# A change to a kernel

A Trainium2 kernel in Tile. Each change is traced through the code before it is run; then its result is given, and at the end why.

## The inputs

From the reference program:

~~~python
D_MODEL = 1024
BATCH = 1
SEQ = 256
DEPTH = 2
HEAD_DIM = 64
N_HEADS_MOBA = 6
N_HEADS_MLA = 4
N_HEADS_FOX = 6
MOBA_BLOCK = 256
MOBA_TOPK = 3
MOBA_Q_BLOCK = 32
Q_BLOCK = 128
MLA_Q_RANK = 256
MLA_KV_RANK = 128
MLA_NOPE_DIM = 64
MLA_ROPE_DIM = 32
MLA_V_DIM = 64
MLA_QK_DIM = MLA_NOPE_DIM + MLA_ROPE_DIM
ROPE_THETA = 10000.0
T5_BUCKETS = 32
T5_MAX_DIST = 1024
D_FF = 2816
CONV_WIDTH = 3
NORM_EPS = 1e-6
NEG_INF = -1e30
W_MOBA = N_HEADS_MOBA * HEAD_DIM
W_MLA = N_HEADS_MLA * MLA_V_DIM
W_FOX = N_HEADS_FOX * HEAD_DIM
MIX_WIDTH = W_MOBA + W_MLA + W_FOX
PROJ_SIZES = (W_MOBA, W_MOBA, W_MOBA, MLA_Q_RANK, MLA_KV_RANK, MLA_ROPE_DIM, W_FOX, W_FOX, W_FOX, N_HEADS_FOX)
PROJ_COLS = sum(PROJ_SIZES)
kernel_name = "hymba_moba_mla_fox_convffn"
_drawn_inputs = setup_inputs
def setup_inputs(seed: int = 0) -> dict:
    key = jax.random.key(seed)
    ks = jax.random.split(key, 20)
    f32 = jnp.float32
    def nrm(k, shape, fan_in):
        return jax.random.normal(k, shape, f32) * (fan_in ** -0.5)
    def gain(k, shape):
        return 1.0 + 0.1 * jax.random.normal(k, shape, f32)
    L = DEPTH
    return {
        "x": jax.random.normal(ks[0], (BATCH, SEQ, D_MODEL), f32),
        "rel_bias": 0.5 * jax.random.normal(ks[1], (T5_BUCKETS, N_HEADS_MOBA), f32),
        "ln_mix_pre": gain(ks[2], (L, D_MODEL)),
        "ln_mix_post": gain(ks[3], (L, D_MODEL)),
        "ln_ffn_pre": gain(ks[4], (L, D_MODEL)),
        "ln_ffn_post": gain(ks[5], (L, D_MODEL)),
        "w_in": nrm(ks[6], (L, D_MODEL, PROJ_COLS), D_MODEL),
        "b_f": 2.0 + 0.5 * jax.random.normal(ks[7], (L, N_HEADS_FOX), f32),
        "q_norm": gain(ks[8], (L, MLA_Q_RANK)),
        "kv_norm": gain(ks[9], (L, MLA_KV_RANK)),
        "w_uq": nrm(ks[10], (L, MLA_Q_RANK, N_HEADS_MLA * MLA_QK_DIM), MLA_Q_RANK),
        "w_ukv": nrm(ks[11], (L, MLA_KV_RANK, N_HEADS_MLA * (MLA_NOPE_DIM + MLA_V_DIM)), MLA_KV_RANK),
        "w_o": nrm(ks[12], (L, MIX_WIDTH, D_MODEL), MIX_WIDTH),
        "w_up": nrm(ks[13], (L, D_MODEL, 2 * D_FF), D_MODEL),
        "conv_w": nrm(ks[14], (L, CONV_WIDTH, 2 * D_FF), CONV_WIDTH),
        "conv_b": 0.01 * jax.random.normal(ks[15], (L, 2 * D_FF), f32),
        "w_down": nrm(ks[16], (L, D_FF, D_MODEL), D_FF),
    }
def setup_inputs(seed=0):
    import zlib
    import numpy as np
    out = dict(_drawn_inputs(seed))
    spreads = {}
    factors = {'conv_b': 4.448}
    for name, (base, spread) in spreads.items():
        noise = np.random.default_rng([zlib.crc32(name.encode()), seed]).standard_normal(out[name].shape)
        drawn = base * np.exp(spread * noise) if base else spread * noise
        out[name] = __import__('jax').numpy.asarray(drawn.astype(out[name].dtype))
    for name, factor in factors.items():
        out[name] = (out[name] * factor).astype(out[name].dtype)
    return out
~~~

## The kernel

This version passes the check below.

~~~python
import math
from contextlib import ExitStack
import numpy as np
import concourse.bass as bass
import concourse.tile as tile
from concourse import mybir
from concourse._compat import with_exitstack
F32 = mybir.dt.float32
F32R = mybir.dt.float32r
AF = mybir.ActivationFunctionType
ALU = mybir.AluOpType
AX = mybir.AxisListType
D = 1024
S = 256
L = 2
HA, HB, HC = 6, 4, 6
PCOLS = 2726
FF = 2816
NJ = FF // 128
EXP_SET, GELU_SET = "natural_log_exp_and_others", "gelu_apprx_tanh_and_others"
NI = NJ // 2
AHEAD = 6
WBUFS = 8
RBUFS = 5
SKEW = 4
EPS = 1e-6
NEG = -1e30
QK = 96
C_U, C_M, C_R = 0, 128, 384
C_W = C_R + 2 * 96
def _consts():
    d = np.zeros((128, 256 + C_W), np.float32)
    c = d[:, 256:]
    p = np.arange(128)
    d[p, p] = 1.0
    c[:, C_U:C_U + 128] = (p[:, None] <= p[None, :])
    d[p, 128 + 127 - p] = 1.0
    j = np.arange(256)
    c[:, C_M:C_M + 256] = np.where(j[None, :] <= p[:, None] + 128, 0.0, NEG)
    inv = (np.float32(10000.0) ** (-np.arange(16, dtype=np.float32) / np.float32(16))).astype(np.float32)
    ang = np.arange(S, dtype=np.float32)[:, None] * inv[None, :]
    cos, sin = np.cos(ang).astype(np.float32), np.sin(ang).astype(np.float32)
    s = np.float32(QK ** -0.5)
    for t in range(2):
        r = slice(t * 128, (t + 1) * 128)
        tab = np.concatenate([cos[r], cos[r], sin[r], cos[r] * s, cos[r] * s, sin[r] * s], axis=1)
        c[:, C_R + t * 96:C_R + (t + 1) * 96] = tab
    n = np.arange(S)
    large = 16 + (np.log(np.maximum(n, 1).astype(np.float32) / np.float32(16))
                  / np.float32(math.log(64)) * np.float32(16)).astype(np.int32)
    bucket = np.where(n < 16, n, np.minimum(large, 31))
    oh = np.zeros((32, 256), np.float32)
    oh[bucket[255 - n], n] = 1.0
    return d, oh
@with_exitstack
def kernel_body(ctx: ExitStack, tc: tile.TileContext, x, rel_bias, ln_mix_pre, ln_mix_post,
                             ln_ffn_pre, ln_ffn_post, w_in, b_f, q_norm, kv_norm, w_uq, w_ukv, w_o,
                             w_up, conv_w, conv_b, w_down, cst_d, oh_d, out):
    nc = tc.nc
    pool = lambda n, b, **k: ctx.enter_context(tc.tile_pool(name=n, bufs=b, **k))
    const = pool("const", 1)
    raw = pool("raw", RBUFS)
    wpool = pool("wpool", WBUFS)
    xtp = pool("xtp", 2)
    q4 = pool("q4", 7)
    lay = pool("lay", 1)
    work = pool("work", 2)
    small = pool("small", 4)
    wk_p = pool("wkp", 8, space=bass.MemoryType.PSUM)
    drm = pool("drm", 1, space=bass.MemoryType.DRAM)
    def wk():
        return wk_p.tile([128, 512], F32, name="wk")
    def acc():
        return [wk(), wk()]
    def t2(shape, dt=F32):
        return work.tile(shape, dt, name="t2", bufs=4)
    def bcast(ap, n):
        return bass.AP(tensor=ap.tensor, offset=ap.offset, ap=[[0, 128], [1, n]])
    def feat_pair():
        xx = xtp.tile([128, 8, 2, S], F32R, name="xx")
        return xx[:, :, 0, :], xx[:, :, 1, :]
    def both(ah, k):
        a = ah[:, k, :]
        p = [list(v) for v in a.ap]
        p[-1][1] = 2 * S
        return bass.AP(tensor=a.tensor, offset=a.offset, ap=p)
    def tok(t):
        return slice(t * 128, t * 128 + 128)
    xt = [const.tile([128, D], F32, name=f"x{t}") for t in range(2)]
    x_v = x.rearrange("b (t p) d -> (b t) p d", p=128)
    cst = const.tile([128, C_W], F32, name="cst")
    ident = const.tile([128, 128], F32, name="ident")
    def gain(ap):
        g = lay.tile([128, D], F32, name="gain", bufs=2)
        nc.sync.dma_start(g, bcast(ap, D))
        return g
    ctx.enter_context(tc.manual_schedule())
    g0 = work.tile([128, D], F32, name="g0", tag="scr", bufs=2)
    nc.gpsimd.memset(g0, 0.0)
    oh = work.tile([32, 256 + HA], F32, name="oh", tag="pr", bufs=4)
    for c in (slice(0, 512), slice(512, 1024)):
        nc.sync.dma_start(xt[0][:, c], x_v[0][:, c])
    nc.scalar.dma_start(ident, cst_d[:, 0:128])
    nc.scalar.dma_start(g0[0:1, :], ln_mix_pre[0:1])
    ones = work.tile([128, 128], F32, name="ones", tag="pr", bufs=4)
    nc.vector.memset(ones, 0.0)
    nc.vector.memset(ones[0:1, :], 1.0)
    warm = t2([128, 512])
    nc.vector.memset(warm, 0.0)
    mhalf = const.tile([128, 1], F32, name="mhalf")
    nc.vector.memset(mhalf, -0.5)
    epsb = const.tile([128, 1], F32, name="epsb")
    nc.vector.memset(epsb, EPS)
    umat = cst[:, C_U:C_U + 128]
    onec = const.tile([128, 1], F32, name="onec")
    nc.vector.memset(onec, 1.0)
    onem = onec.to_broadcast([128, 128])
    mask = cst[:, C_M:C_M + 256]
    wps = wk()
    nc.tensor.matmul(wps, ones, warm, start=True, stop=True)
    gps0 = acc()
    for i in range(2):
        nc.tensor.matmul(gps0[i], ones, g0[:, 512 * i:512 * i + 512], start=True, stop=True)
    def plan():
        for l in range(L):
            wi = w_in[l].rearrange("(k p) c -> p k c", p=128)
            def nat_slabs(nm, c0, n):
                for h in range(4):
                    yield (l, nm, h), (wi[:, 2 * h:2 * h + 2, c0:c0 + n], (2, n))
            def qk_slabs(nm, c0):
                for i in range(6):
                    k = 4 * (i % 2)
                    yield (l, nm, i), (wi[:, k:k + 4, c0 + 256 * (i // 2):c0 + 256 * (i // 2) + 256], (4, 256))
            yield from nat_slabs("c", 1152, 416)
            yield from nat_slabs("v", 768, 384)
            qa_ = list(qk_slabs("qa", 0))
            yield from qa_[:2]
            yield (l, "uq", 0), (w_uq[l].rearrange("(k p) c -> p k c", p=128), (2, 384))
            yield (l, "uk", 0), (w_ukv[l], (512,))
            yield from qa_[2:]
            yield from nat_slabs("f", 2336, 390)
            yield from qk_slabs("qc", 1568)
            wo = w_o[l].rearrange("(k p) c -> k p c", p=128)
            for i in range(8):
                yield (l, "o", i), (wo[i], (1024,))
            wu = w_up[l].rearrange("(k p) c -> p k c", p=128)
            wd = w_down[l].rearrange("(k p) c -> k p c", p=128)
            for i in range(NI + 1):
                if i < 2:
                    for h in range(4):
                        yield (l, "gu", 4 * i + h), ([wu[:, 2 * h:2 * h + 2, c0 + 256 * i:c0 + 256 * i + 256]
                                                      for c0 in (0, FF)], (2, 2, 256))
                elif i < NI:
                    for nm, c0 in (("g", 0), ("u", FF)):
                        for h in range(2):
                            yield (l, nm, 2 * i + h), (wu[:, 4 * h:4 * h + 4, c0 + 256 * i:c0 + 256 * i + 256],
                                                       (4, 256))
                if i:
                    for a in range(2):
                        yield (l, "d", 2 * i - 2 + a), (wd[2 * i - 2 + a], (1024,))
    slabs = list(plan())
    index = {k: i for i, (k, _) in enumerate(slabs)}
    loaded = {}
    nxt = [0]
    staged = []
    nxd = [0]
    done = [0]
    left = [{"d": 4}.get(k[1], 2) for k, _ in slabs]
    hold = [False]
    def shaped(t, shp):
        v = t[:, :int(np.prod(shp))]
        if len(shp) == 3:
            return v.rearrange("p (a g b) -> p a g b", g=shp[1], b=shp[2])
        return v if len(shp) == 1 else v.rearrange("p (a b) -> p a b", b=shp[-1])
    def fetch(upto=10 ** 6, eng=None):
        while nxd[0] < min(nxt[0] + RBUFS, len(slabs), upto):
            _, (src, shp) = slabs[nxd[0]]
            nxd[0] += 1
            st = raw.tile([128, 1024], F32, name="st")
            if len(shp) == 3:
                for g in range(2):
                    nc.sync.dma_start(shaped(st, shp)[:, :, g, :], src[g])
            else:
                (eng or nc.sync).dma_start(shaped(st, shp), src)
            staged.append(st)
    lows = []
    def hi_next():
        key, (_, shp) = slabs[nxt[0]]
        nxt[0] += 1
        n = int(np.prod(shp))
        st = staged.pop(0)
        h = wpool.tile([128, 1024], F32R, name="wh")
        lo = wpool.tile([128, 1024], F32R, name="wl")
        nc.scalar.activation(h[:, :n], st[:, :n], AF.Copy)
        lows.append((h, lo, st, n))
        loaded[key] = (shaped(h, shp), shaped(lo, shp))
    def lo_next():
        if lows:
            h, lo, st, n = lows.pop(0)
            nc.vector.tensor_tensor(lo[:, :n], st[:, :n], h[:, :n].bitcast(F32), op=ALU.subtract)
    def split_next():
        hi_next()
        lo_next()
    def split_last():
        hi_next()
        lo_next()
    def convert(upto):
        fetch()
        while lows:
            lo_next()
        while nxt[0] <= min(upto, len(slabs) - 1) and nxt[0] - done[0] < WBUFS:
            split_next()
            fetch()
    def slab(key):
        i = index[key]
        convert(i if hold[0] else i + AHEAD)
        assert key in loaded, key
        left[i] -= 1
        done[0] += left[i] == 0
        return loaded[key]
    def mm3(o, stat, mov, start, stop):
        nc.tensor.matmul(o, stat[0], mov[0], start=start, stop=False)
        nc.tensor.matmul(o, stat[0], mov[1], start=False, stop=False)
        nc.tensor.matmul(o, stat[1], mov[0], start=False, stop=stop)
    def mm3s(o, pairs, start, stop):
        n = len(pairs)
        for i, (stat, mov) in enumerate(pairs):
            nc.tensor.matmul(o, stat[0], mov[0], start=start and i == 0, stop=False)
            nc.tensor.matmul(o, stat[0], mov[1], start=False, stop=False)
        for i, (stat, mov) in enumerate(pairs):
            nc.tensor.matmul(o, stat[1], mov[0], start=False, stop=stop and i == n - 1)
    def split(src, dh, dl):
        nc.scalar.activation(dh, src, AF.Copy)
        nc.vector.tensor_tensor(dl, src, dh.bitcast(F32), op=ALU.subtract)
    def rstd(ms):
        r = small.tile([128, 1], F32, name="r")
        nc.gpsimd.tensor_tensor(r, ms, epsb, op=ALU.add)
        nc.gpsimd.tensor_tensor(r, r, mhalf, op=ALU.pow)
        return r
    HALF = (slice(0, 512), slice(512, 1024))
    def rstd2(src, then=None):
        junk = work.tile([128, 512], mybir.dt.bfloat16, name="junk", bufs=1)
        ms = small.tile([128, 2], F32, name="ms")
        r = small.tile([128, 2], F32, name="r")
        for i in range(2):
            nc.scalar.activation(junk, src[i], AF.Square, scale=1.0 / 32, accum_out=ms[:, i:i + 1])
            if i == 0 and then is not None:
                then()
        def fin():
            nc.gpsimd.tensor_tensor(r[:, 0:1], ms[:, 0:1], epsb, op=ALU.add)
            nc.gpsimd.tensor_tensor(r[:, 1:2], r[:, 0:1], ms[:, 1:2], op=ALU.add)
            nc.gpsimd.tensor_tensor(r[:, 0:1], r[:, 1:2], mhalf, op=ALU.pow)
            return r[:, 0:1]
        return fin
    def scr():
        return work.tile([128, D], F32, name="scr", bufs=2)
    def prenorm(t, g, then=None, mid=None):
        fin = rstd2([xt[t][:, c] for c in HALF], then)
        if mid is not None:
            mid()
        r = fin()
        hn = scr()
        for i in range(2):
            nc.vector.scalar_tensor_tensor(hn[:, HALF[i]], xt[t][:, HALF[i]], r, g[i], op0=ALU.mult, op1=ALU.mult)
        return hn
    def to_feat(t, hn, xh, xl):
        for q in range(2):
            ps = wk().rearrange("p (c f) -> p c f", c=4)
            for c in range(4):
                nc.tensor.transpose(ps[:, c, :], hn[:, (4 * q + c) * 128:(4 * q + c + 1) * 128], ident)
            s = (slice(None), slice(4 * q, 4 * q + 4), tok(t))
            split(ps, xh[s], xl[s])
    def postnorm(t, a, g, dst=None, mid=None):
        fin = rstd2(a)
        y = scr()
        for i in (0, 1):
            nc.vector.tensor_tensor(y[:, HALF[i]], a[i], g[:, HALF[i]], op=ALU.mult)
        if mid is not None:
            mid()
        r = fin()
        for c in HALF:
            nc.vector.scalar_tensor_tensor(xt[t][:, c], y[:, c], r, xt[t][:, c], op0=ALU.mult, op1=ALU.add)
            if dst is not None:
                nc.sync.dma_start(dst[:, c], xt[t][:, c])
    def halves(g):
        return [g[:, c] for c in HALF]
    wbias = const.tile([128, HA, S], F32, name="wbias")
    hk = []
    def bias_loads():
        nc.gpsimd.dma_start(oh[:, :256], oh_d)
        nc.gpsimd.dma_start(oh[:, 256:], rel_bias)
    def bias_start():
        ps = wk()
        nc.tensor.matmul(ps[:HA, :256], oh[:, 256:], oh[:, :256], start=True, stop=True)
        rr = work.tile([HA, 384], F32, name="rr", tag="pr", bufs=4)
        nc.vector.memset(rr[:, 256:], NEG)
        nc.vector.tensor_copy(rr[:, :256], ps[:HA, :256])
        sd = drm.tile([HA, 384], F32, name="sd")
        nc.gpsimd.dma_start(sd, rr)
        jm = work.tile([128, 128], F32, name="jm", tag="pr", bufs=4)
        nc.gpsimd.dma_start(jm, cst_d[:, 128:256])
        hk.append(xtp.tile([128, HA, S], F32, name="hk", tag="xx"))
        nc.gpsimd.dma_start(hk[0], bass.AP(tensor=sd.tensor, offset=sd.offset, ap=[[1, 128], [384, HA], [1, S]]))
        hk.append(jm)
    def bias_end():
        for i in range(3):
            ps = wk()
            nc.tensor.matmul(ps, hk[1], hk[0][:, 2 * i:2 * i + 2, :].rearrange("p a b -> p (a b)"),
                             start=True, stop=True)
            nc.scalar.activation(wbias[:, 2 * i:2 * i + 2, :].rearrange("p a b -> p (a b)"), ps, AF.Copy)
    act_set = nc.scalar.preload_act_table_set
    out_v = out.rearrange("b (t p) d -> (b t) p d", p=128)
    identr = const.tile([6, 6], F32R, name="identr")
    hn_next = [None, None]
    for l in range(L):
        lc = lay.tile([128, 390], F32, name="lc")
        if l == 0:
            xh, xl = feat_pair()
        else:
            xh, xl = nx
        vs = [q4.tile([128, 1024], F32, name="q4") for _ in range(2)]
        qs = [q4.tile([128, 4, S], F32, name="q4") for _ in range(2)]
        def vtile(kind, t, h):
            if kind == "a":
                return vs[0][:, t * 384 + h * 64:t * 384 + h * 64 + 64]
            if kind == "c":
                return vs[1][:, t * 384 + h * 64:t * 384 + h * 64 + 64]
            return vs[t][:, 768 + h * 64:768 + h * 64 + 64]
        def feat(i):
            return qs[i // 4][:, i % 4, :]
        def nat_piece(ps, nm, t, n, h):
            wh, wl = slab((l, nm, h))
            mm3s(ps[:, :n], [((xh[:, 2 * h + k, tok(t)], xl[:, 2 * h + k, tok(t)]), (wh[:, k, :], wl[:, k, :]))
                             for k in range(2)], h == 0, h == 3)
        def nat(nm, t, n):
            ps = wk()
            for h in range(4):
                nat_piece(ps, nm, t, n, h)
            return ps
        cT_ = lay.tile([128, 2, 3, S], F32R, name="cT", tag="b6")
        cT = [cT_[:, 0], cT_[:, 1]]
        kr = lay.tile([128, 2, 32], F32, name="kr")
        sp = lay.tile([128, 2, 6], F32, name="sp")
        def rope(dst, src, tab, nh):
            cs = tab[:, None, 0:32].to_broadcast([128, nh, 32])
            sn = tab[:, None, 32:48].to_broadcast([128, nh, 16])
            a = work.tile([128, 2, HB, 32], F32, name="rp", tag="junk", bufs=1)[:, :, :nh, :]
            nc.vector.tensor_tensor(a[:, 1, :, 0:16], src[:, :, 16:32], sn, op=ALU.mult)
            nc.vector.tensor_tensor(a[:, 1, :, 16:32], src[:, :, 0:16], sn, op=ALU.mult)
            nc.vector.tensor_tensor(a[:, 0], src, cs, op=ALU.mult)
            nc.vector.tensor_tensor(dst[:, :, 0:16], a[:, 0, :, 0:16], a[:, 1, :, 0:16], op=ALU.subtract)
            nc.vector.tensor_tensor(dst[:, :, 16:32], a[:, 0, :, 16:32], a[:, 1, :, 16:32], op=ALU.add)
        def c_norm(t, ps):
            sq = t2([128, 384])
            cn = t2([128, 384])
            for o, n in ((0, 256), (256, 128)):
                ms = small.tile([128, 1], F32, name="ms")
                nc.scalar.activation(sq[:, o:o + n], ps[:, o:o + n], AF.Square, scale=n ** -0.5, accum_out=ms)
                r = rstd(ms)
                nc.vector.scalar_tensor_tensor(cn[:, o:o + n], ps[:, o:o + n], r, lc[:, o:o + n],
                                               op0=ALU.mult, op1=ALU.mult)
            rope(kr[:, t:t + 1, :], ps[:, None, 384:416], cst[:, C_R + 96 * t:C_R + 96 * t + 48], 1)
            return cn
        def c_feat(t, cn):
            pt = wk()
            for c in range(3):
                nc.tensor.transpose(pt[:, c * 128:c * 128 + 128], cn[:, c * 128:c * 128 + 128], ident)
            split(pt[:, :384].rearrange("p (c f) -> p c f", c=3), cT[0][:, :, tok(t)], cT[1][:, :, tok(t)])
        def f_end(t, ps):
            z = small.tile([128, 6], F32, name="z")
            nc.vector.tensor_tensor(z, ps[:, 384:390], lc[:, 384:390], op=ALU.add)
            nc.scalar.activation(vs[1][:, t * 384:t * 384 + 384], ps[:, :384], AF.Copy)
            az = small.tile([128, 6], F32, name="az")
            nc.vector.scalar_tensor_tensor(az, z, -1.0, z, op0=ALU.mult, op1=ALU.max)
            e = small.tile([128, 6], F32, name="e")
            nc.scalar.activation(e, az, AF.Exp, scale=-1.0)
            u = small.tile([128, 6], F32, name="u")
            nc.vector.tensor_scalar(u, e, 1.0, None, op0=ALU.add)
            lg = small.tile([128, 6], F32, name="lg")
            nc.scalar.activation(lg, u, AF.Ln)
            nc.vector.scalar_tensor_tensor(e, u, -1.0, e, op0=ALU.add, op1=ALU.subtract)
            nc.vector.tensor_tensor(lg, lg, e, op=ALU.subtract)
            nc.vector.tensor_scalar(z, z, -1.0, 0.0, op0=ALU.mult, op1=ALU.max)
            nc.vector.tensor_tensor(sp[:, t, :], z, lg, op=ALU.add)
        def proj(o, nm, i, a, k0, ah, al):
            wh, wl = slab((l, nm, 2 * i + k0 // 4))
            c = slice(a * 128, a * 128 + 128)
            mm3s(o, [((wh[:, k % 4, c], wl[:, k % 4, c]), (ah[:, k, :], al[:, k, :])) for k in range(k0, k0 + 4)],
                 k0 == 0, k0 == 4)
        def qk_end(i, ps, base):
            for a in range(2):
                f = 2 * i + a
                nc.scalar.activation(feat(base + f), ps[:, a, :], AF.Copy, scale=0.125 if f < 3 else 1.0)
        def qk_group(nm, i, base):
            ps = wk().rearrange("p (a b) -> p a b", a=2)
            for a in range(2):
                for k0 in (0, 4):
                    proj(ps[:, a, :], nm, i, a, k0, xh, xl)
            qk_end(i, ps, base)
        qbk = []
        qk_nat = {}
        def mla_up(t):
            uqh, uql = slab((l, "uq", 0))
            ukh, ukl = slab((l, "uk", 0))
            s_ = float(np.float32(QK ** -0.5))
            ps = wk()
            for k in range(2):
                mm3(ps[:, :384], (cT[0][:, k, tok(t)], cT[1][:, k, tok(t)]), (uqh[:, k, :], uql[:, k, :]),
                    k == 0, k == 1)
            pq = ps[:, :384].rearrange("p (h e) -> p h e", e=QK)
            qn = t2([128, HB, QK])
            nc.scalar.activation(qn[:, :, :64], pq[:, :, :64], AF.Copy, scale=s_)
            rope(qn[:, :, 64:], pq[:, :, 64:], cst[:, C_R + 96 * t + 48:C_R + 96 * t + 96], HB)
            pk_ = wk()
            mm3(pk_, (cT[0][:, 2, tok(t)], cT[1][:, 2, tok(t)]), (ukh, ukl), True, True)
            pk = pk_.rearrange("p (h e) -> p h e", e=128)
            kn = t2([128, HB, QK])
            nc.scalar.activation(kn[:, :, :64], pk[:, :, :64], AF.Copy)
            nc.vector.tensor_copy(kn[:, :, 64:], kr[:, t:t + 1, :].to_broadcast([128, HB, 32]))
            nc.scalar.activation(vs[t][:, 768:].rearrange("p (h e) -> p h e", e=64), pk[:, :, 64:], AF.Copy)
            qk_nat[t] = (qn, kn)
        def mla_feat(t):
            for src, dst in zip(qk_nat[t], qbk):
                pt = wk()
                for h in range(HB):
                    nc.tensor.transpose(pt[:QK, h * 128:h * 128 + 128], src[:, h, :], ident)
                nc.scalar.activation(dst[:QK, :, tok(t)], pt[:QK].rearrange("p (h q) -> p h q", h=HB), AF.Copy)
        nb = []
        fx = {}
        def fox_sum():
            gps = wk()
            nc.tensor.matmul(gps[:6, 16:144], sp[:, 0, :], umat, start=True, stop=True)
            nc.tensor.matmul(gps[:6, 144:272], sp[:, 0, :], onem, start=True, stop=False)
            nc.tensor.matmul(gps[:6, 144:272], sp[:, 1, :], umat, start=False, stop=True)
            nc.tensor.matmul(gps[:, 0:6], umat, sp[:, 0, :], start=True, stop=True)
            nc.tensor.matmul(gps[:, 6:12], onem, sp[:, 0, :], start=True, stop=False)
            nc.tensor.matmul(gps[:, 6:12], umat, sp[:, 1, :], start=False, stop=True)
            gr = t2([6, 2, S], F32R)
            split(gps[:6, 16:272], gr[:, 0, :], gr[:, 1, :])
            g = lay.tile([128, 12], F32, name="g")
            nc.vector.tensor_copy(g, gps[:, :12])
            fx["g"], fx["gr"] = g, gr
            nb.extend(lay.tile([128, HC, 128 * (t + 1)], F32, name=f"nb{t}", tag=("b3", "b6")[t]) for t in range(2))
        def fox_bias(i):
            g, gr = fx["g"], fx["gr"]
            ps = wk().rearrange("p (a b) -> p a b", a=2)
            for a in range(2):
                sel = identr[:, 2 * i + a:2 * i + a + 1].to_broadcast([6, 128])
                nc.tensor.matmul(ps[:, a, :], sel, gr[:, 0, :], start=True, stop=False)
                nc.tensor.matmul(ps[:, a, :], sel, gr[:, 1, :], start=False, stop=True)
            for a in range(2):
                h = 2 * i + a
                for t in range(2):
                    n = 128 * (t + 1)
                    nc.vector.scalar_tensor_tensor(nb[t][:, h, :], ps[:, a, :n], g[:, 6 * t + h:6 * t + h + 1],
                                                   mask[:, 256 - n:], op0=ALU.subtract, op1=ALU.add)
        def pair_qk(hds):
            scs = [wk() for _ in hds]
            for t in range(2):
                for (q, k, _, _, _), sc in zip(hds, scs):
                    if t == 0:
                        nc.tensor.matmul(sc[:, :128], q[:, :128], k[:, :128], start=True, stop=True)
                    else:
                        nc.tensor.matmul(sc[:, 128:384], q[:, 128:], k, start=True, stop=True)
            return scs
        RG = (slice(0, 128), slice(128, 384))
        def softmax_exp(hds, scs):
            res = []
            for hd, sc in zip(hds, scs):
                nm = small.tile([128, 2], F32, name="nm")
                sm = small.tile([128, 2], F32, name="sm")
                pr = work.tile([128, 384], F32, name="pr", bufs=4)
                for t in range(2):
                    nc.vector.tensor_tensor_reduce(out=pr[:, RG[t]], in0=sc[:, RG[t]], in1=hd[2][t], scale=-1.0,
                                                   scalar=3.0e38, op0=ALU.add, op1=ALU.min,
                                                   accum_out=nm[:, t:t + 1])
                    nc.scalar.activation(pr[:, RG[t]], pr[:, RG[t]], AF.Exp, scale=-1.0,
                                         bias=nm[:, t:t + 1], accum_out=sm[:, t:t + 1])
                res.append((pr, sm))
            return res
        def softmax_div(res):
            for pr, sm in res:
                ri = small.tile([128, 2], F32, name="ri")
                nc.vector.reciprocal(ri, sm)
                for t in range(2):
                    nc.vector.tensor_scalar(pr[:, RG[t]], pr[:, RG[t]], ri[:, t:t + 1], None, op0=ALU.mult)
            return [pr for pr, _ in res]
        def pair_t(prs):
            out = []
            for pr in prs:
                pT = wk()
                for kb in range(3):
                    nc.tensor.transpose(pT[:, kb * 128:kb * 128 + 128], pr[:, kb * 128:kb * 128 + 128], ident)
                pS = work.tile([128, 384], F32, name="pS", bufs=2)
                nc.scalar.activation(pS, pT[:, :384], AF.Copy)
                out.append(pS)
            return out
        def pair_pv(hds, pSs, o):
            for (_, _, _, v, r), pS in zip(hds, pSs):
                nc.tensor.matmul(o[r, :], v[0], pS[:, :256], start=True, stop=False)
            for (_, _, _, v, r), pS in zip(hds, pSs):
                nc.tensor.matmul(o[r, 128:], v[1], pS[:, 256:], start=False, stop=True)
        def heads():
            for h in range(HA):
                r = slice(64 * (h % 2), 64 * (h % 2) + 64)
                yield (lambda h=h, r=r: (feat(h // 2)[r], feat(3 + h // 2)[r], [wbias[:, h, 128:], wbias[:, h, :]],
                                         [vtile("a", t, h) for t in range(2)], r))
            for h in range(HB):
                r = slice(64 * (h % 2), 64 * (h % 2) + 64)
                yield (lambda h=h, r=r: (qbk[0][:QK, h, :], qbk[1][:QK, h, :], [mask[:, 128:], mask],
                                         [vtile("b", t, h) for t in range(2)], r))
            for h in range(HC):
                r = slice(64 * (h % 2), 64 * (h % 2) + 64)
                yield (lambda h=h, r=r: (feat(6 + h // 2)[r], feat(9 + h // 2)[r], [nb[0][:, h, :], nb[1][:, h, :]],
                                         [vtile("c", t, h) for t in range(2)], r))
        def small_loads():
            nc.sync.dma_start(lc[:, :256], bcast(q_norm[l], 256))
            nc.sync.dma_start(lc[:, 256:384], bcast(kv_norm[l], 128))
            nc.sync.dma_start(lc[:, 384:390], bcast(b_f[l], 6))
        if l == 0:
            act_set(EXP_SET)
            fetch(1)
            hn = [prenorm(0, gps0, lambda: [nc.scalar.dma_start(xt[1][:, c], x_v[1][:, c]) for c in HALF]), None]
            fetch(2, nc.scalar)
            split_next()
            fetch(4, nc.scalar)
            to_feat(0, hn[0], xh, xl)
        else:
            hn = hn_next
        cps = [wk(), wk()]
        vps = [wk(), wk()]
        def c_piece(t, h):
            nat_piece(cps[t], "c", t, 416, h)
        def v_piece(t, h):
            nat_piece(vps[t], "v", t, 384, h)
        def v_end(t):
            nc.scalar.activation(vs[0][:, 384 * t:384 * t + 384], vps[t][:, :384], AF.Copy)
        if l == 0:
            hold[0] = True
            c_piece(0, 0)
            split_next()
            c_piece(0, 1)
            hn[1] = prenorm(1, gps0)
            split_next()
            bias_loads()
            to_feat(1, hn[1], xh, xl)
            small_loads()
            nc.sync.dma_start(cst[:, C_R:], cst_d[:, 256 + C_R:])
            hold[0] = False
            for t, h in ((1, 0), (1, 1), (0, 2), (1, 2), (0, 3), (1, 3)):
                c_piece(t, h)
            nc.vector.tensor_copy(identr, ident[:6, :6])
            cn = [c_norm(t, cps[t]) for t in range(2)]
            bias_start()
            for h in range(4):
                for t in range(2):
                    v_piece(t, h)
            nc.sync.dma_start(cst[:, :C_R], cst_d[:, 256:256 + C_R])
            v_end(0)
            v_end(1)
            c_feat(0, cn[0])
            c_feat(1, cn[1])
        else:
            small_loads()
            hold[0] = False
            c_piece(0, 0)
            c_piece(0, 1)
            c_piece(0, 2)
            c_piece(0, 3)
            cn0 = c_norm(0, cps[0])
            for h in range(3):
                v_piece(0, h)
            to_feat(1, hn[1], xh, xl)
            v_piece(0, 3)
            v_end(0)
            for h in range(4):
                c_piece(1, h)
            cn1 = c_norm(1, cps[1])
            c_feat(0, cn0)
            for h in range(4):
                v_piece(1, h)
            v_end(1)
            c_feat(1, cn1)
        qk_group("qa", 0, 0)
        mla_up(0)
        mla_up(1)
        qk_group("qa", 1, 0)
        g_post = gain(ln_mix_post[l])
        qbk.extend(q4.tile([128, 4, S], F32, name="q4") for _ in range(2))
        qs.append(q4.tile([128, 4, S], F32, name="q4"))
        mla_feat(0)
        if l == 0:
            bias_end()
        mh, ml = feat_pair()
        fill = []
        def f_fill(t):
            st = {}
            def piece(h):
                if h == 0:
                    st["ps"] = wk()
                nat_piece(st["ps"], "f", t, 390, h)
                if h == 3:
                    f_end(t, st["ps"])
            return [(1.0, lambda h=h: piece(h)) for h in range(4)]
        def q_fill(nm, i, base):
            st = {}
            def piece(a, k0):
                if a == 0 and k0 == 0:
                    st["ps"] = wk().rearrange("p (a b) -> p a b", a=2)
                proj(st["ps"][:, a, :], nm, i, a, k0, xh, xl)
                if a == 1 and k0 == 4:
                    qk_end(i, st["ps"], base)
            return [(1.44, lambda a=a, k0=k0: piece(a, k0)) for a in range(2) for k0 in (0, 4)]
        fill += q_fill("qa", 2, 0) + [(1.05, lambda: mla_feat(1))] + f_fill(0) + f_fill(1) + q_fill("qc", 0, 6) + [(1.0, fox_sum)]
        q2 = q_fill("qc", 1, 6)
        for i in range(3):
            fill += [q2[i]] + [q2[3]] * (i == 2) + [(0.5, lambda i=i: fox_bias(i))]
        wacc = {}
        def wo_piece(t, k):
            if t not in wacc:
                wacc[t] = acc()
            a = wacc[t]
            wh, wl = slab((l, "o", k))
            for n in range(2):
                c = slice(n * 512, n * 512 + 512)
                mm3(a[n], (mh[:, k, tok(t)], ml[:, k, tok(t)]), (wh[:, c], wl[:, c]), k == 0, k == 7)
        def pump(us):
            while fill and us > fill[0][0] / 2:
                c, f = fill.pop(0)
                f()
                us -= c
            return us
        hl = list(heads())
        hd, pr, pS = {}, {}, {}
        def step(n, per, ahead=0.5):
            m = n - 1
            hd[n] = [hl[2 * n](), hl[2 * n + 1]()]
            sc = pair_qk(hd[n])
            if m >= 0:
                pS[m] = pair_t(pr[m])
            e = softmax_exp(hd[n], sc)
            had = pump(min(1.45, per))
            pr[n] = softmax_div(e)
            had = pump(per * ahead - 1.45 + had)
            if m >= 0:
                values(m)
            pump(per * (1 - ahead) + had)
        def values(m):
            o = wk()[:, :256]
            pair_pv(hd[m], pS[m], o)
            split(o, mh[:, m, :], ml[:, m, :])
        step(0, 6.9)
        total = sum(c for c, _ in fill)
        for n in range(1, 5):
            step(n, total / 4)
        pump(1e9)
        g_fpre = gain(ln_ffn_pre[l])
        fill += q_fill("qc", 2, 6)
        step(5, 6.0, 1.0)
        pump(1e9)
        for n, wo in ((6, ((0, 0), (0, 1), (0, 2))), (7, ((0, 3), (0, 4)))):
            fill += [(1.4, lambda t=t, k=k: wo_piece(t, k)) for t, k in wo]
            step(n, 1.4 * len(wo))
            pump(1e9)
        act_set(GELU_SET)
        wo_piece(1, 0)
        pS[7] = pair_t(pr[7])
        wo_piece(0, 5)
        wo_piece(0, 6)
        values(7)
        wo_piece(1, 1)
        wo_piece(0, 7)
        hold[0] = True
        for k in (2, 3):
            wo_piece(1, k)
        lo_next()
        postnorm(0, wacc[0], g_post, mid=hi_next)
        lo_next()
        hn0 = prenorm(0, halves(g_fpre), mid=hi_next)
        for k in (4, 5, 6):
            wo_piece(1, k)
        fh, fl = feat_pair()
        to_feat(0, hn0, fh, fl)
        wo_piece(1, 7)
        lo_next()
        fetch()
        hi_next()
        postnorm(1, wacc[1], g_post, mid=split_last)
        lo_next()
        fetch()
        hn1 = prenorm(1, halves(g_fpre), mid=hi_next)
        lo_next()
        split_next()
        hold[0] = False
        ct = t2([88, 2, 128])
        cw = conv_w[l].rearrange("k (j p) -> (k j) p", p=128)
        nc.sync.dma_start(ct[:, 0, :], cw[0:88])
        nc.sync.dma_start(ct[:44, 1, :], cw[88:132])
        nc.sync.dma_start(ct[44:88, 1, :], conv_b[l].rearrange("(j p) -> j p", p=128))
        cv = lay.tile([128, 176], F32, name="cv")
        def conv_prep():
            ps = wk()
            nc.tensor.transpose(ps[:, 0:88], ct[:, 0, :], ident[:88, :88])
            nc.tensor.transpose(ps[:, 88:176], ct[:, 1, :], ident[:88, :88])
            nc.vector.tensor_copy(cv, ps[:, :176])
        def up_nat(i, t, mid=None):
            ps = wk()
            for h in range(4):
                if mid is not None and h == 3:
                    mid()
                wh, wl = [w.rearrange("p k g c -> p k (g c)") for w in slab((l, "gu", 4 * i + h))]
                mm3s(ps, [((fh[:, 2 * h + k, tok(t)], fl[:, 2 * h + k, tok(t)]), (wh[:, k, :], wl[:, k, :]))
                          for k in range(2)], h == 0, h == 3)
            nc.scalar.activation(un[t][:, i, :], ps, AF.Copy)
        def up_feat(i, us):
            for a in range(2):
                for t in range(2):
                    for g in range(2):
                        nc.tensor.transpose(us[a][:, g, tok(t)], un[t][:, i, 256 * g + 128 * a:256 * g + 128 * a + 128],
                                            ident)
            conv_glu(i, us)
        def up(i, us, parts, mid=None):
            for n, (g, a) in enumerate(parts):
                if mid is not None and n == 2:
                    mid()
                ps = wk()
                c = slice(a * 128, a * 128 + 128)
                for k0 in (0, 4):
                    wh, wl = slab((l, "gu"[g], 2 * i + k0 // 4))
                    for k in range(k0, k0 + 4):
                        nc.tensor.matmul(ps, wh[:, k % 4, c], both(fh, k), start=k == 0, stop=False)
                    for k in range(k0, k0 + 4):
                        nc.tensor.matmul(ps[:, :S], wl[:, k % 4, c], fh[:, k, :], start=False, stop=k == 7)
                if a not in us:
                    us[a] = t2([128, 2, S])
                nc.scalar.activation(us[a][:, g, :], ps[:, S:], AF.Copy)
                nc.vector.tensor_tensor(us[a][:, g, :], ps[:, :S], us[a][:, g, :], op=ALU.add)
        def conv_glu(i, us, parts=(0, 1)):
            if i not in hs:
                hp = q4.tile([128, 2, 2, S], F32R, name="hp", tag="q4")
                hs[i] = [(hp[:, a, 0, :], hp[:, a, 1, :]) for a in range(2)]
            ys, ges = {}, {}
            for a in parts:
                j = 2 * i + a
                y = t2([128, 2, S])
                for g in range(2):
                    cj = 22 * g + j
                    nc.scalar.activation(y[:, g, :], us[a][:, g, :], AF.Identity, scale=cv[:, 88 + cj:89 + cj],
                                         bias=cv[:, 132 + cj:133 + cj])
                ys[a] = y
            for a in parts:
                j = 2 * i + a
                y, u = ys[a], us[a]
                for g in range(2):
                    cj = 22 * g + j
                    nc.vector.scalar_tensor_tensor(y[:, g, 1:], u[:, g, :S - 1], cv[:, 44 + cj:45 + cj],
                                                   y[:, g, 1:], op0=ALU.mult, op1=ALU.add)
                    nc.vector.scalar_tensor_tensor(y[:, g, 2:], u[:, g, :S - 2], cv[:, cj:cj + 1],
                                                   y[:, g, 2:], op0=ALU.mult, op1=ALU.add)
                ge = work.tile([128, S], F32, name="ge", tag="pr", bufs=4)
                nc.scalar.activation(ge, y[:, 0, :], AF.Gelu_apprx_tanh)
                ges[a] = ge
            for a in parts:
                hv = work.tile([128, S], F32, name="hv", tag="pr", bufs=4)
                nc.vector.tensor_tensor(hv, ges[a], ys[a][:, 1, :], op=ALU.mult)
                split(hv, *hs[i][a])
        ac = []
        hs = {}
        def down(i, t, ns=(0, 1)):
            for n in ns:
                c = slice(n * 512, n * 512 + 512)
                for a in range(2):
                    j = 2 * i + a
                    wh, wl = slab((l, "d", j))
                    mm3(ac[t][n], (hs[i][a][0][:, tok(t)], hs[i][a][1][:, tok(t)]), (wh[:, c], wl[:, c]),
                        j == 0, j == NJ - 1)
        un = [q4.tile([128, 2, 512], F32, name="un", tag="q4") for _ in range(2)]
        def feat_us():
            return [wk().rearrange("p (a b) -> p a b", a=2) for _ in range(2)]
        up_nat(0, 0)
        up_nat(1, 0, mid=lambda: to_feat(1, hn1, fh, fl))
        up_nat(0, 1)
        conv_prep()
        up_nat(1, 1)
        up_feat(0, feat_us())
        late = []
        last = l == L - 1
        for i in range(2, NI):
            us = {}
            if i < NI - 1:
                up(i, us, ((0, 0), (0, 1), (1, 0), (1, 1)), (lambda: up_feat(1, feat_us())) if i == 2 else None)
                conv_glu(i, us)
            else:
                for a in range(2):
                    up(i, us, ((0, a), (1, a)))
                    conv_glu(i, us, (a,))
                if not last:
                    act_set(EXP_SET)
            if i == 2:
                ac.extend(acc() for _ in range(2))
            if i == 4:
                g_fpost = gain(ln_ffn_post[l])
            if i == 5 and not last:
                g_pre = gain(ln_mix_pre[l + 1])
            for j in ((0, 1) if i == 2 else (i - 1,)):
                down(j, 0)
                if j >= NI - SKEW:
                    late.append(j)
                else:
                    down(j, 1)
        down(late.pop(0), 1)
        down(NI - 1, 0)
        late.append(NI - 1)
        hold[0] = True
        postnorm(0, ac[0], g_fpost, out_v[0] if last else None)
        if not last:
            hn_next[0] = prenorm(0, halves(g_pre))
        down(late.pop(0), 1)
        for n in range(2):
            for j in late:
                if n and j == NI - 1 and not last:
                    xh, xl = feat_pair()
                    to_feat(0, hn_next[0], xh, xl)
                    nx = [xh, xl]
                down(j, 1, (n,))
        if not last:
            convert(index[(l + 1, "c", 3)])
        def two():
            fetch()
            if not last:
                hi_next()
                hi_next()
                lo_next()
        postnorm(1, ac[1], g_fpost, out_v[1] if last else None, mid=two)
        if not last:
            lo_next()
            hn_next[1] = prenorm(1, halves(g_pre), mid=two)
            lo_next()
_INS = ['x', 'rel_bias', 'ln_mix_pre', 'ln_mix_post', 'ln_ffn_pre', 'ln_ffn_post', 'w_in', 'b_f', 'q_norm',
        'kv_norm', 'w_uq', 'w_ukv', 'w_o', 'w_up', 'conv_w', 'conv_b', 'w_down']
_OUTS = [((1, 256, 1024), 'float32')]
def kernel(**inputs):
    import concourse.bacc as _bacc
    import concourse.tile as _tile
    from concourse.bass_utils import run_bass_kernel_spmd as _run
    nc = _bacc.Bacc("TRN2", target_bir_lowering=False, num_devices=1)
    arrays, args = {}, []
    cst, oh = _consts()
    data = {n: inputs[n] for n in _INS}
    data["cst"], data["oh"] = cst, oh
    for name, a in data.items():
        a = np.ascontiguousarray(np.asarray(a))
        arrays[f"in_{name}_dram"] = a
        args.append(nc.dram_tensor(f"in_{name}_dram", a.shape, mybir.dt.from_np(a.dtype), kind="ExternalInput").ap())
    for i, (shape, dtype) in enumerate(_OUTS):
        args.append(nc.dram_tensor(f"out_{i}_dram", shape, mybir.dt.from_np(np.dtype(dtype)),
                                   kind="ExternalOutput").ap())
    with _tile.TileContext(nc) as tc:
        kernel_body(tc, *args)
    r = _run(nc, [arrays], core_ids=[0])
    return r.results[0]["out_0_dram"]
~~~

## The check

Each version is built for the chip and then run in the instruction-level simulator with its race detector on. The run must end, and the outputs must be finite and agree with the reference within bounds. A version can fail by a data race, a semaphore race, a deadlock, NaN or inf, wrong values, a read of memory that it has not written, or a refusal by the build. The simulator fills memory that was never written with NaN and refuses most reads of bytes that still belong to an earlier tile. Tile gives a tile its slot at its first write; tiles of one tag take their slots in the order in which the code first writes them, while other ready work may be reordered; a deadlock over slots is found when the kernel is built.

## Change 1, to the kernel above

~~~diff
--- before.py
+++ after.py
@@ -184,13 +184,20 @@
                 (eng or nc.sync).dma_start(shaped(st, shp), src)
             staged.append(st)
     lows = []
+    extra = {}
+    apart = set()
     def hi_next():
         key, (_, shp) = slabs[nxt[0]]
         nxt[0] += 1
         n = int(np.prod(shp))
         st = staged.pop(0)
-        h = wpool.tile([128, 1024], F32R, name="wh")
-        lo = wpool.tile([128, 1024], F32R, name="wl")
+        if key in extra:
+            h, lo = extra.pop(key)
+            apart.add(key)
+            done[0] += 1
+        else:
+            h = wpool.tile([128, 1024], F32R, name="wh")
+            lo = wpool.tile([128, 1024], F32R, name="wl")
         nc.scalar.activation(h[:, :n], st[:, :n], AF.Copy)
         lows.append((h, lo, st, n))
         loaded[key] = (shaped(h, shp), shaped(lo, shp))
@@ -199,9 +206,6 @@
             h, lo, st, n = lows.pop(0)
             nc.vector.tensor_tensor(lo[:, :n], st[:, :n], h[:, :n].bitcast(F32), op=ALU.subtract)
     def split_next():
-        hi_next()
-        lo_next()
-    def split_last():
         hi_next()
         lo_next()
     def convert(upto):
@@ -216,7 +220,7 @@
         convert(i if hold[0] else i + AHEAD)
         assert key in loaded, key
         left[i] -= 1
-        done[0] += left[i] == 0
+        done[0] += left[i] == 0 and key not in apart
         return loaded[key]
     def mm3(o, stat, mov, start, stop):
         nc.tensor.matmul(o, stat[0], mov[0], start=start, stop=False)
@@ -313,8 +317,8 @@
     identr = const.tile([6, 6], F32R, name="identr")
     hn_next = [None, None]
     for l in range(L):
-        lc = lay.tile([128, 390], F32, name="lc")
         if l == 0:
+            lc = lay.tile([128, 390], F32, name="lc")
             xh, xl = feat_pair()
         else:
             xh, xl = nx
@@ -513,7 +517,7 @@
                 r = slice(64 * (h % 2), 64 * (h % 2) + 64)
                 yield (lambda h=h, r=r: (feat(6 + h // 2)[r], feat(9 + h // 2)[r], [nb[0][:, h, :], nb[1][:, h, :]],
                                          [vtile("c", t, h) for t in range(2)], r))
-        def small_loads():
+        def small_loads(l):
             nc.sync.dma_start(lc[:, :256], bcast(q_norm[l], 256))
             nc.sync.dma_start(lc[:, 256:384], bcast(kv_norm[l], 128))
             nc.sync.dma_start(lc[:, 384:390], bcast(b_f[l], 6))
@@ -544,7 +548,7 @@
             split_next()
             bias_loads()
             to_feat(1, hn[1], xh, xl)
-            small_loads()
+            small_loads(0)
             nc.sync.dma_start(cst[:, C_R:], cst_d[:, 256 + C_R:])
             hold[0] = False
             for t, h in ((1, 0), (1, 1), (0, 2), (1, 2), (0, 3), (1, 3)):
@@ -561,7 +565,6 @@
             c_feat(0, cn[0])
             c_feat(1, cn[1])
         else:
-            small_loads()
             hold[0] = False
             c_piece(0, 0)
             c_piece(0, 1)
@@ -685,12 +688,16 @@
         lo_next()
         fetch()
         hi_next()
-        postnorm(1, wacc[1], g_post, mid=split_last)
+        def three():
+            hi_next()
+            lo_next()
+            hi_next()
+        postnorm(1, wacc[1], g_post, mid=three)
+        lo_next()
         lo_next()
         fetch()
         hn1 = prenorm(1, halves(g_fpre), mid=hi_next)
         lo_next()
-        split_next()
         hold[0] = False
         ct = t2([88, 2, 128])
         cw = conv_w[l].rearrange("k (j p) -> (k j) p", p=128)
@@ -798,6 +805,14 @@
                     act_set(EXP_SET)
             if i == 2:
                 ac.extend(acc() for _ in range(2))
+            if i == 6:
+                ex = xtp.tile([128, 8, 2, S], F32R, name="xx").rearrange("p a b c -> p (a b c)")
+                for j in range(2):
+                    extra[(l, "d", 2 * (NI - SKEW) + j)] = [ex[:, 2048 * j + 1024 * n:2048 * j + 1024 * n + 1024]
+                                                            for n in range(2)]
+                if not last:
+                    lc = lay.tile([128, 390], F32, name="lc")
+                    small_loads(l + 1)
             if i == 4:
                 g_fpost = gain(ln_ffn_post[l])
             if i == 5 and not last:
@@ -812,9 +827,12 @@
         down(NI - 1, 0)
         late.append(NI - 1)
         hold[0] = True
-        postnorm(0, ac[0], g_fpost, out_v[0] if last else None)
+        fetch()
+        postnorm(0, ac[0], g_fpost, out_v[0] if last else None, mid=None if last else hi_next)
         if not last:
-            hn_next[0] = prenorm(0, halves(g_pre))
+            lo_next()
+            hn_next[0] = prenorm(0, halves(g_pre), mid=hi_next)
+            lo_next()
         down(late.pop(0), 1)
         for n in range(2):
             for j in late:
@@ -824,17 +842,19 @@
                     nx = [xh, xl]
                 down(j, 1, (n,))
         if not last:
-            convert(index[(l + 1, "c", 3)])
+            fetch()
+            split_next()
+            hi_next()
         def two():
+            lo_next()
             fetch()
-            if not last:
-                hi_next()
-                hi_next()
-                lo_next()
-        postnorm(1, ac[1], g_fpost, out_v[1] if last else None, mid=two)
+            hi_next()
+            hi_next()
+        postnorm(1, ac[1], g_fpost, out_v[1] if last else None, mid=None if last else two)
         if not last:
             lo_next()
-            hn_next[1] = prenorm(1, halves(g_pre), mid=two)
+            lo_next()
+            hn_next[1] = prenorm(1, halves(g_pre), mid=hi_next)
             lo_next()
 _INS = ['x', 'rel_bias', 'ln_mix_pre', 'ln_mix_post', 'ln_ffn_pre', 'ln_ffn_post', 'w_in', 'b_f', 'q_norm',
         'kv_norm', 'w_uq', 'w_ukv', 'w_o', 'w_up', 'conv_w', 'conv_b', 'w_down']
~~~

### Trace

1. Hunks in order.
- `hi_next`: a key in `extra` takes given views instead of new `wh`/`wl` tiles, joins `apart`, and adds 1 to `done`.
- `split_last` goes; `slab` skips the `done` increment for `apart` keys.
- `lc` (pool `lay`, bufs 1) is made at the top only for layer 0; `small_loads` takes `l`; layer 1's own call is gone.
- Post-attention norm: `three` does hi, lo, hi; one more `lo_next`; the later `split_next` goes.
- `i == 6`: tile `ex` (tag `xx`, bufs 2) backs d14 and d15; the next `lc` is made and loaded.
- Layer end: `hi_next` inside `postnorm(0)` and `prenorm(0)`; `convert(c3)` becomes `fetch, split_next, hi_next`; `two` becomes lo, fetch, hi, hi; the last `prenorm` has one `hi_next`.

2. Are the `ex` views legal? The tile has 8*2*256 = 4096 columns. The views start at 0, 1024, 2048 and 3072, each 1024 long, so the last ends at 4096. The dtype is F32R, as for `wh`, and `shaped(h, (1024,))` returns the view. No overrun.

3. Is d14 still unconverted when `extra` is filled? At i=6 the last slab asked for is u13. `AHEAD` = 6 reaches d10, d11, g14, g15, u14, u15. d14 lies in the block of i=8, behind another whole block. The keys are in place in time.

4. Tag `xx`, two slots. Layer 0 writes xh, then hk, mh, fh, ex, and the next xh. hk ends in `bias_end`; mh takes its slot. fh takes old xh's slot. ex takes mh's slot, whose last reader is `wo_piece(1, 7)`. The next xh takes fh's slot, whose last reader is up(10). Layer 1's mh needs ex free: its last readers are `down(7, 1)`, before the norms. This order holds.

5. `lc`: the old tile's last reader is `f_end` (`lc[:, 384:390]`), well before i=6. The three loads write 0:256, 256:384 and 384:390 from layer l+1. `c_norm` reads the outer `lc`, which is rebound in the same function. Every column is written before its read.

6. Post-attention count, with o0 at index 0. At `wo_piece(0,7)`, done = 2 (o0, o1), so conversion stops at nxt = 10. Two hi calls give 12, and o2..o7 finish, so done = 8 with 4 live. Then one hi and three in which two are hi: nxt = 15. The final hi gives 16, or 8 live (gu0..gu7). `fetch` had staged indices 12 to 16 before these three pops, and staged up to 19 before the fourth. The lows queue is emptied by one lo in `three` and two after it. The region stays at 8 and is sound.

7. Layer end, count of live `wh` tiles. The uses per slab match `left`: d has 4, all others 2, so `nxt - done` equals the `wh` tiles in use, with d14 and d15 excluded. In the loop, j=7, 8, 9 go to `late`. At `down(9, 0)`, d16..d19 are live. `convert(i + AHEAD)` from d18 reaches c2, capped by `nxt[0] - done[0] < WBUFS`. It converts as far as d20, d21, c0, c1: 8 live, nxt = c2. `down(7, 1)` then finishes only d14 and d15, which free no `wh` slot. `down(10, 0)` finds the cap full.

8. `postnorm(0, ..., mid=hi_next)` now writes c2, the ninth `wh` tile, and `prenorm` writes c3, the tenth. Which release serves them? d16 and d17, finished by `down(8, 1)`, later in the code. Does that PE work need ScalarE work behind the hi? It reads `hs[8]` and d16/d17 and writes `ac[1]`, all prepared earlier. So ScalarE waits for TensorE and no cycle closes here, if the engines are scheduled separately.

9. After the remaining `down` calls all d slabs are finished: live are c0, c1, c2, c3 (4). `split_next` writes v0 (5), `hi_next` v1 (6), `two` v2 and v3 (7, 8). Then `hn_next[1] = prenorm(1, halves(g_pre), mid=hi_next)` writes the next slab, qa0: nine live against 8 slots. The former code ended at v3, exactly 8.

10. What can free a slot for qa0? Each c and v slab needs its t=0 and its t=1 use. The earliest t=1 use is `c_piece(1, 0)` in layer 1. It reads `xh[..., tok(1)]`, written by `to_feat(1, hn[1], xh, xl)`, whose `split` begins with `nc.scalar.activation(dh, src, AF.Copy)`. That copy stands on ScalarE behind the qa0 activation. The Trainium skill's PSUM page calls the ScalarE queue strict FIFO, so on the chip a blocked head is not passed; that does not settle what the build's scheduler does.

11. Can anything else break this? `hn[1]` itself is reachable: its squares precede the hi, and GpSimd and VectorE do the rest. The t=0 pieces can run, but they leave one use on every slab. The `done` cap guards only `convert`, not an explicit `hi_next`. The cycle is: qa0's hi waits for c0's release; that waits for `c_piece(1,0)`; that waits for the ScalarE copy of `to_feat(1)`; that stands after qa0's hi. Only a scheduler that moves the later copy ahead of the blocked activation would avoid it. The kernel enters `tc.manual_schedule()`, whose body is not printed; its name points to written order per engine.

12. Raw slots at this place: `fetch` at nxt = v0 stages v0..v3 and qa0, and v0's low is done. The fetch in `two` follows `lo_next` of v1, so two `st` slots are free for two loads. No fault there. The final layer passes `mid=None` and adds no conversion.

13. Weighing: views, `lc`, the `xx` rotation and the values all hold. The fault met is the ninth `wh` tile before layer 1, whose release depends on ScalarE work written after it. The forecast is a slot deadlock reported at build; the doubt is whether the schedule may reorder ScalarE work around the blocked write.

Verdict before the run: it deadlocks (chance of passing: 27 in 100).

### Result

The version deadlocked.

~~~text
DeadlockException: Deadlock detected!
Tile wh_3546 (needed by I-3548, InstActivation from kernel.py::201) is waiting for a slot of tag 'wh' (without tag= or offset=, a tile's tag is its name) of pool 'wpool' (bufs=8); all of that tag's slots are held by wh_3349, wh_3379, wh_3429, wh_3443, wh_3508, wh_3512, wh_3528, wh_3531.
Tile st_3571 (needed by I-3572, InstDMACopy from kernel.py::184) is waiting for a slot of tag 'st' (without tag= or offset=, a tile's tag is its name) of pool 'raw' (bufs=5); all of that tag's slots are held by st_3455, st_3524, st_3526, st_3567, st_3569.
If the tiles on a line above must be live at the same time, raise bufs= for their tag or give some of them another tag.
  line 878, in kernel: with _tile.TileContext(nc) as tc:
~~~

## Trying a fix

Steps 9 to 11 found it: wh_3546 is qa0, written by I-3548. The eight holders are c0 to v3, with v0 and v1 as wh_3508 and wh_3512, and v2 and v3 as wh_3528 and wh_3531. The st_3571 line follows from it, since the blocked copy keeps qa0's st_3455.

~~~diff
--- before.py
+++ after.py
@@ -850,8 +850,6 @@
             fetch()
             hi_next()
-            hi_next()
         postnorm(1, ac[1], g_fpost, out_v[1] if last else None, mid=None if last else two)
         if not last:
-            lo_next()
             lo_next()
             hn_next[1] = prenorm(1, halves(g_pre), mid=hi_next)
~~~

`two` now writes v2 and the last `prenorm` writes v3, so layer 1 starts with eight `wh` tiles for eight slots. qa0 is left to `convert`, whose cap holds it until `c_piece(1, 0)` frees c0. Each hi keeps its lo, and qa0 to qa2 fill the five `st` slots. The earlier c2 and c3 writes got their slots. The remaining risk is a fault in layer 1, around `ex` or the early `lc`, that the deadlock hid. Chance of passing: 86 in 100.

The patched version passed the check.

The run confirms that eight `wh` tiles at the layer end let both layers pass the check, with `ex` and the early `lc` in place; it was not run on a chip. The patch cures the fault and adds no wait. It gives up converting qa0 inside the last `prenorm`; `convert` now does that in layer 1. `hi_next` stays without a guard, also in the post-attention norms, where eight tiles rest on a hand count.

## Why change 1 failed

A tile that needs a ninth slot must have a release that does not depend on work queued behind its own write. The eight slots come from `WBUFS`. The kernel enters `tc.manual_schedule()`, and the deadlock shows that the build did not get round the blocked write by reordering.

Before the change the layer end also called `hi_next` with no test of the count, but its calls stopped at v3, exactly eight. `convert` tests `nxt[0] - done[0] < WBUFS` and so left qa0 until layer 1 had finished c0.

On a chip. The build stops while the instructions are being ordered, so no program exists and nothing reaches a chip.

The trace in hindsight. The forecast was right. Steps 9 to 11 decided it and hold. Step 8 is borne out: c2 and c3 got slots, which `down(8, 1)` frees by finishing d16 and d17. Step 12 looked at the fetch in `two`; the message's `st` line arises at the layer 1 fetch, behind the same block. Step 11 rested on a guess about `tc.manual_schedule()`, whose body is not printed; the result shows that no reordering rescued the activation. The patched version bears out step 13 on the views, `lc`, the `xx` rotation and the values.

To carry over. When a change adds an explicit conversion that skips the slot count, add up the live tiles of its tag at each such write. Where a write needs more than the slots, check whether the release that it waits for needs, directly or through other engines, an instruction queued behind that write.
